# A change to a kernel

A Trainium2 kernel in raw Bass. Each change is traced through the code before it is run; then its result is given, and at the end why.

## The inputs

From the reference program:

~~~python
D_MODEL = 1024
BATCH = 1
SEQ = 256
DEPTH = 1
CONV_W = D_MODEL
CONV_K = 3
M_HEADS = 8
M_V = D_MODEL
M_DV = M_V // M_HEADS
M_DK = M_DV // 2
M_QK = M_HEADS * M_DK
QK_CONV_K = 4
CHUNK = 64
P_HEADS = 8
N_KEYS = 128
N_EXPERTS = N_KEYS * N_KEYS
P_TOPK = 16
P_DQ = 256
P_DKH = P_DQ // 2
P_BLOCK = 128
EPS = 1e-6
_IN_SIZES = (CONV_W, CONV_W, CONV_W, M_QK, M_QK, M_V, M_V, M_HEADS, M_HEADS, D_MODEL, D_MODEL)
IN_WIDTH = sum(_IN_SIZES)
SPLIT_IDX = tuple(int(s) for s in np.cumsum(_IN_SIZES)[:-1])
HEAD_DIM = 64
N_ATTN_HEADS = 8
ATTN_WIDTH = N_ATTN_HEADS * HEAD_DIM
LRU_WIDTH = D_MODEL - ATTN_WIDTH
N_LRU_BLOCKS = 8
LRU_BLOCK = LRU_WIDTH // N_LRU_BLOCKS
MIX_WIDTH = ATTN_WIDTH + LRU_WIDTH
IN_WIDTH_2 = 3 * ATTN_WIDTH + 2 * LRU_WIDTH
CONV_WIDTH = 4
LRU_C = 8.0
D_FF = 4 * D_MODEL
BLOCK_Q = 128
_drawn_inputs = setup_inputs
def setup_inputs(seed=0):
    out = dict(first_inputs(seed))
    for name, value in second_inputs(seed + 1).items():
        if name != "x":
            out[name + "_2"] = value
    return out
def setup_inputs(seed=0):
    import zlib
    import numpy as np
    out = dict(_drawn_inputs(seed))
    spreads = {}
    factors = {'norm1_pre': 2.814,
     'norm1_post': 3.609,
     'b_igate': 64.0,
     'mh_norm_w': 6.229,
     'norm2_post': 8.0,
     'norm1_g_2': 4.39,
     'conv_b_2': 6.39,
     'b_rg_2': 37.788,
     'b_ig_2': 31.492,
     'q_norm_g_2': 8.0,
     'k_norm_g_2': 8.0,
     'norm2_g_2': 9.342}
    for name, (base, spread) in spreads.items():
        noise = np.random.default_rng([zlib.crc32(name.encode()), seed]).standard_normal(out[name].shape)
        drawn = base * np.exp(spread * noise) if base else spread * noise
        out[name] = __import__('jax').numpy.asarray(drawn.astype(out[name].dtype))
    for name, factor in factors.items():
        out[name] = (out[name] * factor).astype(out[name].dtype)
    return out
~~~

## The kernel

This version passes the check below. Parts that the changes do not touch are left out, as marked.

~~~python
import numpy as np
import concourse.bass as bass
from concourse import mybir
from contextlib import ExitStack
def build_program(nc, A, out, dump=None):
    f32 = mybir.dt.float32
    bf16 = mybir.dt.bfloat16
    f32r = mybir.dt.float32r
    u32 = mybir.dt.uint32
    ALU = mybir.AluOpType
    AF = mybir.ActivationFunctionType
    AX = mybir.AxisListType
    EPS = 1e-6
    NEG = -1.0e30
    LOWEST = -3.4e38
    T, D = 256, 1024
    NS = 5
    NB = 3
    NG = 12
    ctx = ExitStack()
    def sem(name):
        return ctx.enter_context(nc.semaphore(name))
    class Queue:
        def __init__(self, name):
            self.sem = sem("s_" + name)
            self.n = 0
            self.seen = {}
            self.todo = []
        def wait(self, *tokens):
            for t in tokens:
                if t is not None and self.seen.get(id(t[0]), 0) < t[1]:
                    self.seen[id(t[0])] = t[1]
                    self.todo.append(lambda e, t=t: e.wait_ge(t[0], t[1]))
        def do(self, fn, *tokens):
            self.wait(*tokens)
            self.n += 1
            self.todo.append(lambda e: fn(e).then_inc(self.sem, 1))
            return (self.sem, self.n)
        def quiet(self, fn, *tokens):
            self.wait(*tokens)
            self.todo.append(fn)
    with ctx:
        def sb(name, shape, dt=f32):
            return ctx.enter_context(nc.sbuf_tensor(name, shape, dt))
        PE, DV, AC, PO, SP = [Queue(n) for n in ("pe", "dve", "act", "pool", "sp")]
        phase = [None]
        def next_phase():
            if phase[0] is not None:
                phase[0].close()
            phase[0] = ExitStack()
            ctx.push(phase[0])
        def ph(name, shape, dt=f32):
            return phase[0].enter_context(nc.sbuf_tensor(name, shape, dt))
# ... lines 54 to 64 left out
        ada = sb("ada", [128, 16])
        cs = sb("cs", [128, 8])
        sm = sb("sm", [128, 160])
        gb = sb("gb", [8, 2])
# ... lines 69 to 72 left out
        banks = [ctx.enter_context(nc.psum_tensor(f"bank{i}", [128, 512], f32)) for i in range(8)]
        class Banks:
            def __init__(self):
                self.at = 0
                self.held = [False] * 8
                self.after = [()] * 8
            def get(self):
                while self.held[self.at % 8]:
                    self.at += 1
                b = self.at % 8
                self.at += 1
                self.held[b] = True
                PE.wait(*self.after[b])
                return b, banks[b]
            def done(self, b, *tokens):
                self.held[b] = False
                self.after[b] = tokens
        PB = Banks()
        def mm(o, l, r, start, stop, *tokens, last=False, skip=False):
            kw = {"skip_group_check": True} if skip else {}
            f = lambda e: e.matmul(o, l, r, start=start, stop=stop, **kw)
            return PE.do(f, *tokens) if last else PE.quiet(f, *tokens)
        def tr(o, i, n, *tokens, last=False):
            f = lambda e: e.transpose(o, i, ident[0:n, 0:n])
            return PE.do(f, *tokens) if last else PE.quiet(f, *tokens)
        def dma(q, dst, src, s, *tokens):
            q.quiet(lambda e: e.dma_start(dst, src).then_inc(s, 16), *tokens)
        def pe_now():
            return (PE.sem, PE.n)
        def stt(q, o, a, s, b_, op0, op1, *tokens):
            return q.do(lambda e: e.scalar_tensor_tensor(out=o, in0=a, scalar=s, in1=b_, op0=op0, op1=op1), *tokens)
        def ts(q, o, a, s1, s2, op0, op1, *tokens):
            if s2 is None:
                return q.do(lambda e: e.tensor_scalar(o, a, s1, None, op0), *tokens)
            return q.do(lambda e: e.tensor_scalar(o, a, s1, s2, op0, op1), *tokens)
        def tt_(q, o, a, b_, op, *tokens):
            return q.do(lambda e: e.tensor_tensor(o, a, b_, op), *tokens)
        def act(o, i, f, *tokens, bias=0.0, scale=1.0, accum=None):
            kw = {}
            if accum is not None:
                kw["accum_out"] = accum
            if isinstance(bias, float) and bias == 0.0:
                return AC.do(lambda e: e.activation(o, i, f, scale=scale, **kw), *tokens)
            return AC.do(lambda e: e.activation(o, i, f, bias=bias, scale=scale, **kw), *tokens)
        def memset(q, t, v, *tokens):
            return q.do(lambda e: e.memset(t, v), *tokens)
        def lows(q, lo, src, hi, *tokens):
            return tt_(q, lo, src, hi.bitcast(f32), ALU.subtract, *tokens)
        def km(a, c0, n):
            return a.rearrange("(k p) c -> p k c", p=128)[:, :, c0:c0 + n]
        order = []
        chunk_of = []
        def plan(name, src, cuts=None):
            order.append((name, src))
            if cuts:
                for c in range(2):
                    chunk_of.append((name, len(order) - 1, c, cuts))
        def plan_f(name, w, c0, n):
            for j in range(n // 256):
                plan((name, j), km(w, c0 + 256 * j, 256), "cols")
        def plan_t(name, w, c0):
            for j in range(w.shape[0] // 512):
                plan((name, j), km(w[512 * j:512 * j + 512, :], c0, 512), "rows")
        W_IN = A["w_in"][0]
# ... lines 137 to 141 left out
        plan_t("v1", W_IN, 4608)
        rest = []
        for j in range(4):
            rest.append((("c", j), km(W_IN, 256 * j, 256)))
        for j in range(4):
            rest.append((("x", j), km(W_IN, 2048 + 256 * j, 256)))
        for j in range(4):
            rest.append((("b", j), km(W_IN, 1024 + 256 * j, 256)))
        for j in range(4):
            rest.append((("ga", j), km(W_IN, 6160 + 256 * j, 256)))
            rest.append((("wa", j), km(A["w_branch_a"][0], 256 * j, 256)))
        for j in range(4):
            rest.append((("o", j), km(W_IN, 5120 + 256 * j, 256)))
        for j in range(4):
            rest.append((("gm", j), km(W_IN, 7184 + 256 * j, 256)))
            rest.append((("wm", j), km(A["w_branch_m"][0], 256 * j, 256)))
        for i, (nm, src) in enumerate(rest):
            plan(nm, src, "cols")
            if i % 2:
                j, k0 = 4 + i // 4, 512 * (i // 2 % 2)
                plan(("ada", j, i // 2 % 2), km(A["w_ada"][0][k0:k0 + 512, :], 512 * j, 512))
        plan_t("wo0", A["w_out"][0], 0)
        plan_t("wo1", A["w_out"][0], 512)
        plan(("sk", 0), A["peer_subkeys"][0].rearrange("h c n d -> n (h c) d"))
# ... lines 166 to 177 left out
        at_of = {o[0]: i for i, o in enumerate(order)}
        ring_sem = [sem(f"s_ring{i}") for i in range(NS)]
        def slot(i):
            src = order[i][1]
            return ring[i % NS][:, 0:src.shape[1] * src.shape[2]].rearrange("p (k c) -> p k c", k=src.shape[1])
        def load(i, *tokens):
            if i < len(order):
                dma(SP, slot(i), order[i][1], ring_sem[i % NS], *tokens)
        def arrived(i):
            return (ring_sem[i % NS], 16 * (i // NS + 1))
        class Chunks:
            def __init__(self):
                self.split_at = 0
                self.at = 0
                self.used = [None] * NB
                self.tok = {}
# ... lines 194 to 214 left out
            def take(self, name):
                n = self.at
                self.at += 1
                assert chunk_of[n][0] == name, (chunk_of[n][0], name)
                while self.split_at < min(n + NB, len(chunk_of)):
                    self.split()
                hi, lo, th, tl = self.tok[n]
                PE.wait(th, tl)
                return n, hi, lo
            def done(self, n, t):
                self.used[n % NB] = t
        CH = Chunks()
        def rows(a):
            return a.rearrange("(r p) -> r p", p=128)
# ... lines 229 to 231 left out
        s_g = sem("s_g")
        s_if = sem("s_if")
# ... lines 234 to 250 left out
        hh = ph("hh", [128, 8, T], f32r)
        hl = ph("hl", [128, 8, T], f32r)
        yh = ph("yh", [128, 8, T], f32r)
        yl = ph("yl", [128, 8, T], f32r)
        pad = ph("pad", [128, 8, 260])
        cg = ph("cg", [128, 8, T])
        qkT = ph("qkT", [128, 8, T])
        vx = ph("vx", [128, 2, 8, 129])
        ya = ph("ya", [128, 8, T])
        xn = ph("xn", [128, 2, D])
        gates = ph("gates", [8, 4, T])
        ones8 = ph("ones8", [8, T])
        scr = ph("scr", [128, 1664])
        bc0 = ph("bc0", [128, D])
        accd = ph("accd", [128, 2, 512])
        nb = ph("nb", [128, D])
        sgt = ph("sgt", [128, 2, T])
        wif = ph("wif", [128, 8, 16])
        sel = ph("sel", [8, 8, 128])
        def select(t, pattern, base, cm, op, fill, *tokens):
            return PO.do(lambda e: e.affine_select(out=t, in_=t, compare_op=op, fill=fill, base=base,
                                                   pattern=pattern, channel_multiplier=cm), *tokens)
        t = memset(PO, ident[:, :], 0.0)
        T_id = select(ident[:, :], [[-1, 128]], 0, 1, ALU.not_equal, 1.0, t)
        t = memset(PO, sel[:, :, :], 0.0)
        T_sel = select(sel[:, :, :], [[-1, 8], [0, 128]], 0, 1, ALU.not_equal, 1.0, t)
        T_ones8 = memset(PO, ones8[:, :], 1.0)
        t = memset(PO, masks[:, :], 0.0)
        t = select(masks[:, 0:128], [[1, 128]], 0, -1, ALU.is_ge, NEG, t)
        T_masks = select(masks[:, 256:384], [[1, 128]], 0, -1, ALU.is_ge, NEG, t)
        t = memset(PO, tri[:, :, :], -1.0)
        T_tri = select(tri[:, 0, :], [[-1, 128]], 0, 1, ALU.is_ge, 0.0, t)
        T_iota = PO.do(lambda e: e.iota(iota16[:, :], pattern=[[1, 16]], base=0, channel_multiplier=0,
                                        allow_small_or_imprecise_dtypes=True))
        t = memset(PO, mneg[:, :], 0.0)
        T_mneg = select(mneg[:, :], [[1, 128]], 0, -1, ALU.is_gt, NEG, t)
        T_vo = memset(PO, vx[:, :, :, 128:129], 1.0)
        T_pad3 = memset(PO, pad[:, :, 0:3], 0.0)
        P1 = [(0, rows(A["norm1_post"][0])), (8, rows(A["mh_norm_w"][0])), (16, rows(A["norm2_pre"][0])),
              (24, rows(A["norm2_post"][0])), (32, rows(A["norm1_g_2"][0])),
              (40, A["conv_w_2"][0].rearrange("j (r p) -> (j r) p", p=128)), (56, rows(A["conv_b_2"][0])),
              (60, rows(A["b_rg_2"][0])), (64, rows(A["b_ig_2"][0])), (68, rows(A["lru_lambda_2"][0])),
              (72, rows(A["norm2_g_2"][0]))]
        dma(PO, wif[:, :, :], km(W_IN, 6144, 16), s_if)
        dma(PO, gb[:, 0:1], A["b_igate"].rearrange("a h -> h a"), s_g)
        dma(PO, gb[:, 1:2], A["b_fgate"].rearrange("a h -> h a"), s_g)
        for r0, src in P1:
            dma(PO, rows1[r0:r0 + src.shape[0], :], src, s_p1)
# ... lines 299 to 302 left out
        bc = [bc0[:, :], bcs[:, 1, :], bcs[:, 0, :], bcs[:, 2, :]]
        b, pb = PB.get()
        t = tr(pb[:, 0:120], rows0[0:120, :], 120, T_id, T_p0, last=True)
        T_pc0 = DV.do(lambda e, pb=pb: e.tensor_copy(pc0[:, :], pb[:, 0:120]), t)
        T_cs = AC.do(lambda e: e.activation(cs[:, :], pc0[:, 0:8], AF.Silu), T_pc0)
        PB.done(b, T_pc0)
        bada, n1pre, ca_w, cqk_w = pc0[:, 8:56], pc0[:, 56:64], pc0[:, 64:88], pc0[:, 88:120]
        mh_w = pc1[:, 8:16]
        cw2, cb2, brg, big, lam = pc1[:, 40:56], pc1[:, 56:60], pc1[:, 60:64], pc1[:, 64:68], pc1[:, 68:72]
        def rstd(n_out, ssq, tokens, cnt=1024.0):
            t = ts(DV, n_out, ssq, 1.0 / cnt, EPS, ALU.mult, ALU.add, *tokens)
            t = act(n_out, n_out, AF.Sqrt, t)
            return DV.do(lambda e: e.reciprocal(n_out, n_out), t)
        def row_rstd(a, junk, *tokens):
            t = act(junk, xs[:, a, :], AF.Square, *tokens, accum=sm[:, a:a + 1])
            return rstd(sm[:, 2 + a:3 + a], sm[:, a:a + 1], (t,))
        held = []
        def normed_x():
            for a in range(2):
                t = row_rstd(a, xn[:, a, :], T_x)
                tn = ts(DV, xn[:, a, :], xs[:, a, :], sm[:, 2 + a:3 + a], None, ALU.mult, None, t)
                for g in range(2):
                    b, pb = PB.get()
                    for f in range(4):
                        k = 4 * g + f
                        t = tr(pb[:, 128 * f:128 * f + 128], xn[:, a, 128 * k:128 * k + 128], 128, tn, last=(f == 3))
                    held.append((a, g, b, pb, t))
        for j in range(8):
            n = at_of[("adc", j)]
            w = slot(n)
            b, pb = PB.get()
            PE.wait(arrived(n), T_cs)
            for f in range(2):
                for k in range(8):
                    t = mm(pb[:, f:f + 1], w[:, k, 128 * f:128 * f + 128], cs[:, k:k + 1], k == 0, k == 7,
                           last=(f == 1 and k == 7))
            load(n + NS, t)
            T_ada = tt_(DV, ada[:, 2 * j:2 * j + 2], pb[:, 0:2], bada[:, 2 * j:2 * j + 2], ALU.add, t, T_pc0)
            PB.done(b, T_ada)
            if j == 3:
                normed_x()
        S1 = sm[:, 8:16]
        T_s1 = stt(DV, S1, ada[:, 8:16], 1.0, n1pre, ALU.add, ALU.mult, T_ada, T_pc0)
        PO.wait(T_s1)
        for j, o in enumerate((2, 3, 4, 5)):
            dma(PO, bc[j], A["b_ada"][0][1024 * o:1024 * o + 1024].partition_broadcast(128), s_bc[j])
        dma(PO, nb[:, :], A["norm1_post"][0].partition_broadcast(128), s_nb)
        T_h = []
        for a, g, b, pb, t in held:
            for f in range(4):
                k = 4 * g + f
                dst = cg[:, k, 128 * a:128 * a + 128]
                src = pb[:, 128 * f:128 * f + 128]
                if g:
                    e = act(dst, src, AF.Identity, t, T_s1, scale=S1[:, k:k + 1], bias=ada[:, k:k + 1])
                else:
                    e = ts(DV, dst, src, S1[:, k:k + 1], ada[:, k:k + 1], ALU.mult, ALU.add, t, T_s1)
            PB.done(b, e)
            T_h.append(e)
        T_hs = []
        for g in range(4):
            s_ = slice(2 * g, 2 * g + 2)
            t = act(hh[:, s_, :], cg[:, s_, :], AF.Copy, *T_h)
            t2 = lows(DV, hl[:, s_, :], cg[:, s_, :], hh[:, s_, :], t, *T_h)
            T_hs += [t, t2]
        def product(name, xh, xl_, tokens=(), tn=None):
            n, hi, lo = CH.take(name)
            b, pb = PB.get()
            PE.wait(*tokens)
            for k in range(8):
                mm(pb[:, 0:256], hi[:, k, :], xh[:, k, :], k == 0, False)
                mm(pb[:, 0:256], hi[:, k, :], xl_[:, k, :], False, False)
            for k in range(8):
                t = mm(pb[:, 0:256], lo[:, k, :], xh[:, k, :], False, k == 7, last=(k == 7))
            CH.done(n, t)
            return b, pb, t
        def token_product(name, xh, xl_, tokens=()):
            two = [PB.get(), PB.get()]
            PE.wait(*tokens)
            for j in range(2):
                for c in range(2):
                    n, hi, lo = CH.take((name, j))
                    for a in range(2):
                        o = two[a][1][:, :]
                        for kk in range(2):
                            k = 4 * j + 2 * c + kk
                            s_ = slice(128 * a, 128 * a + 128)
                            mm(o, xh[:, k, s_], hi[:, kk, :], k == 0, False)
                            mm(o, xh[:, k, s_], lo[:, kk, :], False, False)
                            t = mm(o, xl_[:, k, s_], hi[:, kk, :], False, k == 7, last=(kk == 1))
                        if a == 0:
                            t0 = t
                    CH.done(n, t)
            return [(two[0][0], two[0][1], t0), (two[1][0], two[1][1], t)]
        T_qk = []
        for half, name in enumerate(("q", "k")):
            for f in range(4):
                g = 4 * half + f
                b, pb, t = product((name, f // 2), hh, hl, T_hs)
                t = act(pad[:, g, 3:259], pb[:, 0:256], AF.Copy, t)
                PB.done(b, t)
                c_ = ts(DV, cg[:, g, :], pad[:, g, 0:256], cqk_w[:, g:g + 1], None, ALU.mult, None, t, T_pad3, *T_hs)
                for j in range(1, 4):
                    c_ = stt(DV, cg[:, g, :], pad[:, g, j:j + 256], cqk_w[:, 8 * j + g:8 * j + g + 1], cg[:, g, :],
                             ALU.mult, ALU.add, c_)
                T_qk.append(c_)
        T_qk = [act(qkT[:, :, :], cg[:, :, :], AF.Silu, *T_qk)]
        b, pb = PB.get()
        PE.wait((s_if, 16), *T_hs)
        for g in range(2):
            for k in range(8):
                for x_ in (hh, hl):
                    t = mm(pb[0:8, 256 * g:256 * g + 256], wif[:, k, 8 * g:8 * g + 8], x_[:, k, :].bitcast(f32),
                           k == 0 and x_ is hh, k == 7 and x_ is hl, last=(g == 1 and k == 7 and x_ is hl))
        G = lambda i: gates[:, i, :]
        t1 = ts(DV, G(0), pb[0:8, 0:256], gb[:, 0:1], None, ALU.add, None, t, (s_g, 32))
        t2 = ts(DV, G(1), pb[0:8, 256:512], gb[:, 1:2], None, ALU.add, None)
        PB.done(b, t2)
        t = act(G(2), G(1), AF.Abs, t2)
        t = act(G(2), G(2), AF.Exp, t, scale=-1.0)
        t = act(G(2), G(2), AF.Ln, t, bias=1.0)
        t = stt(DV, G(1), G(1), 0.0, G(2), ALU.min, ALU.subtract, t)
        t = DV.do(lambda e: e.tensor_tensor_scan(G(2), ones8[:, :], G(1), 0.0, ALU.mult, ALU.add), t, T_ones8)
        T_a = tt_(DV, G(0), G(0), G(2), ALU.subtract, t, t1)
        T_M = DV.do(lambda e: e.tensor_tensor_scan(G(1), G(0), G(0), 0.0, ALU.max, ALU.max), T_a)
        t = tt_(DV, G(2), G(1), G(2), ALU.add, T_M)
        T_nM = ts(DV, G(3), G(1), -1.0, None, ALU.mult, None, T_M)
        t_em = act(G(2), G(2), AF.Exp, t, scale=-1.0)
        aT = sm[:, 16:32]
        emT = sm[:, 32:48]
        T_v = []
        for j in range(2):
            for a, (b, pb, t) in enumerate(token_product(f"v{j}", hh, hl)):
                t = AC.do(lambda e, pb=pb, a=a, j=j: e.activation(
                    vx[:, a, 4 * j:4 * j + 4, 0:128], pb[:, :].rearrange("p (h c) -> p h c", h=4), AF.Copy), t)
                PB.done(b, t)
                T_v.append(t)
        b, pb = PB.get()
        for i in range(2):
            tr(pb[:, 8 * i:8 * i + 8], G(0)[:, 128 * i:128 * i + 128], 8, T_a)
        for i in range(2):
            t = tr(pb[:, 16 + 8 * i:24 + 8 * i], G(2)[:, 128 * i:128 * i + 128], 8, t_em, last=(i == 1))
        T_cols = DV.do(lambda e, pb=pb: e.tensor_copy(sm[:, 16:48], pb[:, 0:32]), t)
        PB.done(b, T_cols)
        b, pb = PB.get()
        t = tr(pb[:, 0:82], rows1[0:82, :], 82, T_p1, last=True)
        T_pc1 = DV.do(lambda e, pb=pb: e.tensor_copy(pc1[:, :], pb[:, 0:82]), t)
        PB.done(b, T_pc1)
# ... lines 451 to 458 left out
        def mlstm():
            ready = {}
            for hh_ in range(9):
                if hh_ < 8:
                    h = hh_
                    W, S = wbuf[h % 2], sbuf_[h % 2]
                    r0 = 64 * (h % 2)
                    qh, kh = qkT[r0:r0 + 64, h // 2, :], qkT[r0:r0 + 64, 4 + h // 2, :]
                    b1, p1 = PB.get()
                    t1 = mm(p1[:, 0:256], sel[:, h, :], G(3), True, True, T_nM, T_sel, last=True)
                    b2, p2 = PB.get()
                    PE.wait(*T_qk)
                    mm(p2[:, 0:256], kh[:, 0:128], qh, True, True)
                    t2 = mm(p2[:, 256:384], kh[:, 128:256], qh[:, 128:256], True, True, last=True)
                    t = stt(DV, W[:, 0:256], p1[:, 0:256], aT[:, h:h + 1], masks[:, 0:256], ALU.add, ALU.min,
                            t1, T_cols, T_masks)
                    t = stt(DV, W[:, 256:384], p1[:, 128:256], aT[:, 8 + h:9 + h], masks[:, 256:384], ALU.add, ALU.min)
                    PB.done(b1, t)
                    t = act(W, W, AF.Exp, t)
                    t = stt(DV, S, p2[:, 0:384], 0.125, W, ALU.mult, ALU.mult, t, t2, s_free[h % 2])
                    PB.done(b2, t)
                    ready[h] = t
                if hh_ >= 1:
                    h = hh_ - 1
                    S = sbuf_[h % 2]
                    b3, p3 = PB.get()
                    PE.wait(*T_v, T_vo, ready[h])
                    mm(p3[:, 0:129], S[:, 0:128], vx[:, 0, h, :], True, True)
                    mm(p3[:, 129:258], S[:, 128:256], vx[:, 0, h, :], True, False)
                    t = mm(p3[:, 129:258], S[:, 256:384], vx[:, 1, h, :], False, True, last=True)
                    s_free[h % 2] = t
                    d2 = dn.rearrange("p (a h) -> p a h", a=2)[:, :, h:h + 1]
                    e2 = emT.rearrange("p (a h) -> p a h", a=2)[:, :, h:h + 1]
                    dd = p3[:, 0:258].rearrange("p (a c) -> p a c", a=2)[:, :, 128:129]
                    t = stt(DV, d2, dd, -1.0, e2, ALU.mult, ALU.max, t)
                    t = tt_(DV, d2, dd, d2, ALU.max, t)
                    t = DV.do(lambda e, d2=d2: e.reciprocal(d2, d2), t)
                    for a in range(2):
                        r = dn[:, 8 * a + h:8 * a + h + 1]
                        n_ = p3[:, 129 * a:129 * a + 128]
                        act(hm[:, 8 * a + h, :], n_, AF.Copy, t, scale=r)
                        t3 = act(sq, n_, AF.Square, t, (AC.sem, AC.n), scale=r, accum=ssm[:, 8 * a + h:8 * a + h + 1])
                    PB.done(b3, t3)
                    T_hm.append(t3)
                yield
        M = mlstm()
        NBT = {0: (s_nb, 16)}
        acc_free = [None, None]
        ADA = {}
        def ada_rest():
            for sec in range(4):
                for half in range(2):
                    j = 4 + 2 * sec + half
                    acc = accd[:, j % 2, :]
                    for i in range(2):
                        n = at_of[("ada", j, i)]
                        w = slot(n)
                        for k in range(4):
                            sc = cs[:, 4 * i + k:4 * i + k + 1]
                            if i == 0 and k == 0:
                                t = ts(DV, acc, w[:, k, :], sc, None, ALU.mult, None, arrived(n), T_cs, acc_free[j % 2])
                            else:
                                t = stt(DV, acc, w[:, k, :], sc, acc, ALU.mult, ALU.add, arrived(n), t)
                        load(n + NS, t)
                        yield
                    b, pb = PB.get()
                    t = mm(pb[:, :], ones_f[:, :], acc, True, True, t, T_onesf, last=True)
                    acc_free[j % 2] = t
                    s_ = slice(512 * half, 512 * half + 512)
                    o = bc[sec][:, s_]
                    if sec == 2:
                        t = stt(DV, o, pb[:, :], 1.0, o, ALU.add, ALU.add, t, (s_bc[sec], 16))
                    else:
                        t = tt_(DV, o, pb[:, :], o, ALU.add, t, (s_bc[sec], 16))
                    PB.done(b, t)
                    if sec != 1:
                        t = tt_(DV, o, o, nb[:, s_], ALU.mult, t, NBT[0])
                    ADA[j] = t
                nxt = {0: "norm2_pre", 2: "norm2_post"}.get(sec)
                if nxt:
                    dma(PO, nb[:, :], A[nxt][0].partition_broadcast(128), s_nb, t)
                    NBT[0] = (s_nb, NBT[0][1] + 16)
        ones_f = ph("ones_f", [128, 128])
        T_onesf = memset(PO, ones_f[:, :], 1.0)
        R = ada_rest()
        def step(g):
            for _ in g:
                return
        T_c = []
        for f in range(8):
            b, pb, t = product(("c", f // 2), hh, hl)
            t = act(cg[:, f, :], pb[:, 0:256], AF.Copy, t, *T_qk)
            PB.done(b, t)
            T_c.append(t)
            if f % 4 == 3:
                step(R)
            step(M)
        T_pad2 = memset(PO, pad[:, :, 0:2], 0.0, *T_qk)
        T_u = []
        for g in range(8):
            b, pb, t = product(("x", g // 2), hh, hl)
            t = tt_(DV, pad[:, g, 2:258], pb[:, 0:256], cg[:, g, :], ALU.mult, t, T_c[g], *T_qk)
            PB.done(b, t)
            c_ = ts(DV, ya[:, g, :], pad[:, g, 0:256], ca_w[:, g:g + 1], None, ALU.mult, None, t, T_pad2)
            for k in range(1, 3):
                c_ = stt(DV, ya[:, g, :], pad[:, g, k:k + 256], ca_w[:, 8 * k + g:8 * k + g + 1], ya[:, g, :],
                         ALU.mult, ALU.add, c_)
            T_u.append(c_)
            if g % 4 == 3:
                step(R)
            step(M)
        T_ya = []
        for g in range(8):
            b, pb, t = product(("b", g // 2), hh, hl)
            t = tt_(DV, ya[:, g, :], pb[:, 0:256], ya[:, g, :], ALU.mult, t, T_u[g])
            PB.done(b, t)
            t = act(yh[:, g, :], ya[:, g, :], AF.Copy, t)
            T_ya.append(lows(PO, yl[:, g, :], ya[:, g, :], yh[:, g, :], t))
            if g % 4 == 3:
                step(R)
        for _ in M:
            pass
        rsm = sm[:, 80:96]
        t = rstd(rsm, ssm, (T_hm[-1],), 128.0)
        T_n = []
        for a in range(2):
            T_n.append(tt_(DV, hm[:, 8 * a:8 * a + 8, :], hm[:, 8 * a:8 * a + 8, :],
                           rsm[:, 8 * a:8 * a + 8].unsqueeze(2).to_broadcast([128, 8, 128]), ALU.mult, t))
        sg_free = [None, None]
        m1 = ya
        T_m1 = []
        def gated(gname, wname, f, xh, xl_, tokens):
            b, pb, t = product((gname, f // 2), hh, hl)
            tg = act(sgt[:, f % 2, :], pb[:, 0:256], AF.Sigmoid, t, sg_free[f % 2])
            PB.done(b, tg)
            return tg
        def branch(gname, wname, xh, xl_, tokens, out_):
            for j in range(4):
                tg = [gated(gname, wname, 2 * j + i, xh, xl_, tokens) for i in range(2)]
                for i in range(2):
                    f = 2 * j + i
                    b, pb, t = product((wname, j), xh, xl_, tokens)
                    t = tt_(DV, out_[:, f, :], pb[:, 0:256], sgt[:, f % 2, :], ALU.mult, t, tg[i], *tokens)
                    PB.done(b, t)
                    sg_free[f % 2] = t
                    yield f, t
        m1 = pad[:, :, 0:256]
        for f, t in branch("ga", "wa", yh, yl, T_ya, m1):
            T_m1.append(t)
            if f % 2:
                step(R)
        pe_a = pe_now()
        hp = []
        T_ym = []
        for h in range(8):
            b, pb, t = product(("o", h // 2), hh, hl)
            tg = act(sgt[:, h % 2, :], pb[:, 0:256], AF.Sigmoid, t, sg_free[h % 2])
            PB.done(b, tg)
            b, pb = PB.get()
            tr(pb[:, 0:128], hm[:, h, :], 128, T_n[0])
            t = tr(pb[:, 128:256], hm[:, 8 + h, :], 128, T_n[1], last=True)
            t = stt(DV, ya[:, h, :], pb[:, 0:256], mh_w[:, h:h + 1], sgt[:, h % 2, :], ALU.mult, ALU.mult,
                    t, tg, T_pc1, *T_ya)
            sg_free[h % 2] = t
            PB.done(b, t)
            t = act(yh[:, h, :], ya[:, h, :], AF.Copy, t, pe_a)
            T_ym += [t, lows(PO, yl[:, h, :], ya[:, h, :], yh[:, h, :], t, pe_a)]
            if h % 4 == 3:
                step(R)
        mix = qkT
        for f, t in branch("gm", "wm", yh, yl, T_ym, mix):
            T_mix = tt_(DV, mix[:, f, :], mix[:, f, :], m1[:, f, :], ALU.add, t, T_m1[f])
            if f % 2:
                step(R)
        t_mx = []
        for g in range(4):
            s_ = slice(2 * g, 2 * g + 2)
            t = act(hh[:, s_, :], mix[:, s_, :], AF.Copy, T_mix, pe_now())
            t_mx += [t, lows(DV, hl[:, s_, :], mix[:, s_, :], hh[:, s_, :], t, T_mix)]
        def add_normed(a, pair, bcr, tbc, jk, *tj):
            sq2 = sm[:, 120 + 4 * a:122 + 4 * a]
            r = sm[:, 122 + 4 * a:123 + 4 * a]
            for j, (b, pb, t) in enumerate(pair):
                t = act(jk[:, 512 * j:512 * j + 512], pb[:, :], AF.Square, t, *tbc, *tj, accum=sq2[:, j:j + 1])
            t = tt_(DV, r, sq2[:, 0:1], sq2[:, 1:2], ALU.add, t)
            t = rstd(r, r, (t,))
            res = []
            for j, (b, pb, _) in enumerate(pair):
                t2 = stt(DV, jk[:, 512 * j:512 * j + 512], pb[:, :], r, bcr[:, 512 * j:512 * j + 512], ALU.mult, ALU.mult, t)
                PB.done(b, t2)
                res.append(tt_(DV, xs[:, a, 512 * j:512 * j + 512], xs[:, a, 512 * j:512 * j + 512],
                               jk[:, 512 * j:512 * j + 512], ALU.add, t2))
            return res
        r0_ = token_product("wo0", hh, hl, t_mx)
        r1_ = token_product("wo1", hh, hl)
        for _ in R:
            pass
        jk = cg[:, :, :].rearrange("p a b -> p (a b)")
        T_x1 = [add_normed(a, (r0_[a], r1_[a]), bc[0], (ADA[4], ADA[5]), jk[:, 1024 * a:1024 * a + 1024])
                for a in range(2)]
        P1_END = (*T_x1[0], *T_x1[1], pe_now(), (PO.sem, PO.n), (AC.sem, AC.n))
        if dump is not None and dump[0] == "x1":
            dma(SP, out[0][0:128, :], xs[:, 0, :], s_x, *T_x1[0])
            dma(SP, out[0][128:256, :], xs[:, 1, :], s_x, *T_x1[1])
            SP.wait((s_x, 64))
        next_phase()
        h2t = ph("h2t", [128, 2, D])
# ... lines 666 to 674 left out
        h2h = sub.enter_context(nc.sbuf_tensor("h2h", [128, 8, T], f32r))
        h2l = sub.enter_context(nc.sbuf_tensor("h2l", [128, 8, T], f32r))
# ... lines 677 to 710 left out
        def scores(a, g, *tokens):
            b, pb = PB.get()
            PE.wait(*T_sk, *T_q)
            for f in range(4):
                t = mm(pb[:, 128 * f:128 * f + 128], qT[:, 4 * g + f, 128 * a:128 * a + 128], skT[:, 4 * g + f, :],
                       True, True, last=(f == 3))
            t = act(sct[:, 4 * g:4 * g + 4, :], pb[:, :].rearrange("p (a b) -> p a b", a=4), AF.Copy, t, *tokens)
            PB.done(b, t)
            return t
# ... lines 720 to 733 left out
        def gather(table, idx, *tokens):
            n = g_n[0]
            g_n[0] += 1
            s = n % NG
            PO.quiet(lambda e: e.indirect_dma_start(
                out=gbuf[:, s, :], out_offset=None, in_=table,
                in_offset=bass.IndirectOffsetOnAxis(ap=idx, axis=0)).then_inc(g_sem[s], 16), *g_free[s], *tokens)
            return s, (g_sem[s], 16 * (n // NG + 1))
# ... lines 742 to 805 left out
        def dot(n, k):
            a, h = its[n]
            s, tg = gather(u_t, ei[:, a, 16 * h + k:16 * h + k + 1], routed[n][0])
            o = gbuf[:, s, :]
            z = za[:, n % 2, k:k + 1]
            t = DV.do(lambda e: e.tensor_tensor_reduce(o, o, h2t[:, a, :], 1.0, 0.0, ALU.mult, ALU.add, z),
                      tg, T_h2, a_done[n % 2])
            g_free[s] = (t,)
            t_dot[n] = t
        def weight(n):
            _, t_r, ex, sme = routed[n]
            z, av = za[:, n % 2, 0:16], za[:, n % 2, 16:32]
            t = act(av, z, AF.Gelu_apprx_tanh, t_dot[n], v_done[n % 2])
            a_done[n % 2] = stt(DV, av, av, sme, ex, ALU.mult, ALU.mult, t, t_r)
        v_done = [None, None]
        dg_n = [0]
        dg_free = [None] * 4
        def combine(n, k, acc):
            a, h = its[n]
            s, tg = gather(v_t, ei[:, a, 16 * h + k:16 * h + k + 1])
# ... lines 826 to 828 left out
            td = act(d, ident[:, :], AF.Copy, a_done[n % 2], dg_free[i], scale=za[:, n % 2, 16 + k:17 + k])
            PE.wait(tg, td)
            for j in range(2):
                t = mm(acc[j][1][:, :], d, gbuf[:, s, 512 * j:512 * j + 512], h == 0 and k == 0, h == 7 and k == 15,
# ... lines 833 to 846 left out
        acc = None
# ... lines 848 to 868 left out
        if dump is not None and dump[0] == "x2":
            dma(SP, out[0][0:128, :], xs[:, 0, :], s_x, *T_x2[0])
            dma(SP, out[0][128:256, :], xs[:, 1, :], s_x, *T_x2[1])
            SP.wait((s_x, 64))
        next_phase()
        h3h = ph("h3h", [128, 8, T], f32r)
# ... lines 875 to 877 left out
        def ph(name, shape, dt=f32):
            return inner.enter_context(nc.sbuf_tensor(name, shape, dt))
# ... lines 880 to 903 left out
        def scaled_norm(a, g, tx, *free):
            t = row_rstd(a, xn3[:, a, :], *tx, *free)
            return stt(DV, xn3[:, a, :], xs[:, a, :], sm[:, 2 + a:3 + a], g, ALU.mult, ALU.mult, t, T_n2)
# ... lines 907 to 928 left out
        for a, (b, pb, t) in enumerate(token_product("v2", h3h, h3l)):
# ... lines 930 to 1004 left out
        AT = attention()
# ... lines 1006 to 1009 left out
        t2 = act(l3, l2, AF.Ln, t)
# ... lines 1011 to 1015 left out
        t2 = ts(DV, l0, lam, -1.0, 0.0, ALU.mult, ALU.max, t)
# ... lines 1017 to 1033 left out
        t1 = act(tmp[:, :, :], rg[:, :, :], AF.Tanh, t_la)
        t_e = act(rg[:, :, :], rg[:, :, :], AF.Exp, t1)
        T_gl = []
        def gl_product(f):
            b, pb, t = product(("gl", f // 2), h3h, h3l)
            t = DV.do(lambda e: e.tensor_copy(gl[:, f, :], pb[:, 0:256]), t)
            PB.done(b, t)
            T_gl.append(t)
# ... lines 1042 to 1071 left out
        r0_ = token_product("wp0", mxh, mxl, T_mx)
# ... lines 1073 to 1104 left out
        for g in range(32):
            n, hi, lo = CH.take(("dn", g // 2))
            PE.wait(T_g[g])
            for a in range(2):
                l_h, l_l = gh[:, g, 128 * a:128 * a + 128], gl_[:, g, 128 * a:128 * a + 128]
# ... lines 1110 to 1125 left out
        if dump is None:
            SP.wait((s_out, 64))
        block = ctx.enter_context(nc.Block())
        @block.sync
        def _(e):
            for f in SP.todo:
                f(e)
        @block.tensor
        def _(e):
            for f in PE.todo:
                f(e)
        @block.scalar
        def _(e):
            for f in AC.todo:
                f(e)
        @block.vector
        def _(e):
            for f in DV.todo:
                f(e)
        @block.gpsimd
        def _(e):
            for f in PO.todo:
                f(e)
_INS = ["x", "c", "w_ada", "b_ada", "norm1_pre", "norm1_post", "w_in", "conv_a_w", "conv_qk_w", "b_igate",
# ... lines 1150 to 1152 left out
def kernel(**inputs):
# ... lines 1154 to 1157 left out
    for name in _INS:
        a = np.ascontiguousarray(inputs[name])
        arrays[f"in_{name}"] = a
        aps[name] = nc.dram_tensor(f"in_{name}", a.shape, mybir.dt.from_np(a.dtype), kind="ExternalInput").ap()
    out = nc.dram_tensor("out_x", (1, 256, 1024), mybir.dt.float32, kind="ExternalOutput").ap()
# ... lines 1163 to 1166 left out
~~~

## The check

Each version is built for the chip and then run in the instruction-level simulator with its race detector on. The run must end, and the outputs must be finite and agree with the reference within bounds. A version can fail by a data race, a semaphore race, a deadlock, NaN or inf, wrong values, a read of memory that it has not written, or a refusal by the build. The simulator fills memory that was never written with NaN and refuses most reads of bytes that still belong to an earlier tile. The race detector takes semaphore waits and drains, with what follows from them, as order. Queue order serves between TensorE's matmuls and transposes, except in the row-tile case below; on another engine it does not order a compute instruction's write after an earlier compute instruction's read, whatever the distance. It also counts as data races, when nothing orders them, two engines on one PSUM bank and 32-partition quadrant, reads included; two matmuls from different row tiles of one tiling mode into one bank and quadrant; and two Pool instructions in which different Q7 cores both read or both write the same 16 partitions, the cores being counted from each operand's start partition. A wait on an engine's compute instruction covers its earlier compute instructions. Most reads of SBUF or PSUM bytes last written under another tensor's name are refused, padding included.

## Change 1, to the kernel above

~~~diff
--- before.py
+++ after.py
@@ -155,6 +155,7 @@
         for j in range(4):
             rest.append((("gm", j), km(W_IN, 7184 + 256 * j, 256)))
             rest.append((("wm", j), km(A["w_branch_m"][0], 256 * j, 256)))
+        rest[-8:] = rest[-8::2] + rest[-7::2]
         for i, (nm, src) in enumerate(rest):
             plan(nm, src, "cols")
             if i % 2:
@@ -267,6 +268,7 @@
         sgt = ph("sgt", [128, 2, T])
         wif = ph("wif", [128, 8, 16])
         sel = ph("sel", [8, 8, 128])
+        ones_f = ph("ones_f", [128, 128])
         def select(t, pattern, base, cm, op, fill, *tokens):
             return PO.do(lambda e: e.affine_select(out=t, in_=t, compare_op=op, fill=fill, base=base,
                                                    pattern=pattern, channel_multiplier=cm), *tokens)
@@ -274,6 +276,7 @@
         T_id = select(ident[:, :], [[-1, 128]], 0, 1, ALU.not_equal, 1.0, t)
         t = memset(PO, sel[:, :, :], 0.0)
         T_sel = select(sel[:, :, :], [[-1, 8], [0, 128]], 0, 1, ALU.not_equal, 1.0, t)
+        T_onesf = memset(PO, ones_f[:, :], 1.0)
         T_ones8 = memset(PO, ones8[:, :], 1.0)
         t = memset(PO, masks[:, :], 0.0)
         t = select(masks[:, 0:128], [[1, 128]], 0, -1, ALU.is_ge, NEG, t)
@@ -284,6 +287,8 @@
                                         allow_small_or_imprecise_dtypes=True))
         t = memset(PO, mneg[:, :], 0.0)
         T_mneg = select(mneg[:, :], [[1, 128]], 0, -1, ALU.is_gt, NEG, t)
+        T_wz = memset(PO, yh[:, :, 16:136], 0.0)
+        T_wz = memset(PO, yl[:, :, 16:136], 0.0)
         T_vo = memset(PO, vx[:, :, :, 128:129], 1.0)
         T_pad3 = memset(PO, pad[:, :, 0:3], 0.0)
         P1 = [(0, rows(A["norm1_post"][0])), (8, rows(A["mh_norm_w"][0])), (16, rows(A["norm2_pre"][0])),
@@ -327,20 +332,30 @@
                         k = 4 * g + f
                         t = tr(pb[:, 128 * f:128 * f + 128], xn[:, a, 128 * k:128 * k + 128], 128, tn, last=(f == 3))
                     held.append((a, g, b, pb, t))
-        for j in range(8):
-            n = at_of[("adc", j)]
-            w = slot(n)
-            b, pb = PB.get()
-            PE.wait(arrived(n), T_cs)
-            for f in range(2):
-                for k in range(8):
-                    t = mm(pb[:, f:f + 1], w[:, k, 128 * f:128 * f + 128], cs[:, k:k + 1], k == 0, k == 7,
-                           last=(f == 1 and k == 7))
-            load(n + NS, t)
-            T_ada = tt_(DV, ada[:, 2 * j:2 * j + 2], pb[:, 0:2], bada[:, 2 * j:2 * j + 2], ALU.add, t, T_pc0)
-            PB.done(b, T_ada)
-            if j == 3:
+        acc_free = [None, None]
+        b, pb = PB.get()
+        for j in range(0, 8, 2):
+            acc = [accd[:, i, 0:256] for i in range(2)]
+            ns = [at_of[("adc", j + i)] for i in range(2)]
+            tt2 = [None, None]
+            for k in range(8):
+                for i in range(2):
+                    w = slot(ns[i])[:, k, :]
+                    if k == 0:
+                        tt2[i] = ts(DV, acc[i], w, cs[:, 0:1], None, ALU.mult, None, arrived(ns[i]), T_cs, acc_free[i])
+                    else:
+                        tt2[i] = stt(DV, acc[i], w, cs[:, k:k + 1], acc[i], ALU.mult, ALU.add, tt2[i])
+            for i in range(2):
+                load(ns[i] + NS, tt2[i])
+                for f in range(2):
+                    c = 2 * (j + i) + f
+                    t = mm(pb[:, c:c + 1], acc[i][:, 128 * f:128 * f + 128], ones_f[:, 0:1], True, True, tt2[i],
+                           T_onesf, last=True)
+                acc_free[i] = t
+            if j == 4:
                 normed_x()
+        T_ada = tt_(DV, ada[:, :], pb[:, 0:16], bada[:, 0:16], ALU.add, t, T_pc0)
+        PB.done(b, T_ada)
         S1 = sm[:, 8:16]
         T_s1 = stt(DV, S1, ada[:, 8:16], 1.0, n1pre, ALU.add, ALU.mult, T_ada, T_pc0)
         PO.wait(T_s1)
@@ -376,7 +391,7 @@
                 t = mm(pb[:, 0:256], lo[:, k, :], xh[:, k, :], False, k == 7, last=(k == 7))
             CH.done(n, t)
             return b, pb, t
-        def token_product(name, xh, xl_, tokens=()):
+        def token_product(name, xh, xl_, tokens=(), per_k=None):
             two = [PB.get(), PB.get()]
             PE.wait(*tokens)
             for j in range(2):
@@ -386,6 +401,8 @@
                         o = two[a][1][:, :]
                         for kk in range(2):
                             k = 4 * j + 2 * c + kk
+                            if per_k:
+                                PE.wait(*per_k[k])
                             s_ = slice(128 * a, 128 * a + 128)
                             mm(o, xh[:, k, s_], hi[:, kk, :], k == 0, False)
                             mm(o, xh[:, k, s_], lo[:, kk, :], False, False)
@@ -407,27 +424,35 @@
                              ALU.mult, ALU.add, c_)
                 T_qk.append(c_)
         T_qk = [act(qkT[:, :, :], cg[:, :, :], AF.Silu, *T_qk)]
-        b, pb = PB.get()
-        PE.wait((s_if, 16), *T_hs)
+        t = act(yh[:, :, 0:16], wif[:, :, :], AF.Copy, (s_if, 16))
+        t2 = lows(PO, yl[:, :, 0:16], wif[:, :, :], yh[:, :, 0:16], t)
+        gb_, gp = PB.get()
+        PE.wait(t, t2, T_wz, *T_hs)
         for g in range(2):
+            c_ = slice(8 * g, 8 * g + 128)
+            o = gp[:, 256 * g:256 * g + 256]
             for k in range(8):
-                for x_ in (hh, hl):
-                    t = mm(pb[0:8, 256 * g:256 * g + 256], wif[:, k, 8 * g:8 * g + 8], x_[:, k, :].bitcast(f32),
-                           k == 0 and x_ is hh, k == 7 and x_ is hl, last=(g == 1 and k == 7 and x_ is hl))
+                mm(o, yh[:, k, c_], hh[:, k, :], k == 0, False)
+                mm(o, yh[:, k, c_], hl[:, k, :], False, False)
+                t = mm(o, yl[:, k, c_], hh[:, k, :], False, k == 7, last=(k == 7))
+        t_gates = t
+        t_wz = t
+        def gate_rows():
+            t1 = ts(DV, G(0), gp[0:8, 0:256], gb[:, 0:1], None, ALU.add, None, t_gates, (s_g, 32))
+            t2 = ts(DV, G(1), gp[0:8, 256:512], gb[:, 1:2], None, ALU.add, None)
+            PB.done(gb_, t2)
+            t = act(G(2), G(1), AF.Abs, t2)
+            t = act(G(2), G(2), AF.Exp, t, scale=-1.0)
+            t = act(G(2), G(2), AF.Ln, t, bias=1.0)
+            t = stt(DV, G(1), G(1), 0.0, G(2), ALU.min, ALU.subtract, t)
+            t = DV.do(lambda e: e.tensor_tensor_scan(G(2), ones8[:, :], G(1), 0.0, ALU.mult, ALU.add), t, T_ones8)
+            T_a = tt_(DV, G(0), G(0), G(2), ALU.subtract, t, t1)
+            T_M = DV.do(lambda e: e.tensor_tensor_scan(G(1), G(0), G(0), 0.0, ALU.max, ALU.max), T_a)
+            t = tt_(DV, G(2), G(1), G(2), ALU.add, T_M)
+            T_nM = ts(DV, G(3), G(1), -1.0, None, ALU.mult, None, T_M)
+            t_em = act(G(2), G(2), AF.Exp, t, scale=-1.0)
+            return T_a, T_nM, t_em
         G = lambda i: gates[:, i, :]
-        t1 = ts(DV, G(0), pb[0:8, 0:256], gb[:, 0:1], None, ALU.add, None, t, (s_g, 32))
-        t2 = ts(DV, G(1), pb[0:8, 256:512], gb[:, 1:2], None, ALU.add, None)
-        PB.done(b, t2)
-        t = act(G(2), G(1), AF.Abs, t2)
-        t = act(G(2), G(2), AF.Exp, t, scale=-1.0)
-        t = act(G(2), G(2), AF.Ln, t, bias=1.0)
-        t = stt(DV, G(1), G(1), 0.0, G(2), ALU.min, ALU.subtract, t)
-        t = DV.do(lambda e: e.tensor_tensor_scan(G(2), ones8[:, :], G(1), 0.0, ALU.mult, ALU.add), t, T_ones8)
-        T_a = tt_(DV, G(0), G(0), G(2), ALU.subtract, t, t1)
-        T_M = DV.do(lambda e: e.tensor_tensor_scan(G(1), G(0), G(0), 0.0, ALU.max, ALU.max), T_a)
-        t = tt_(DV, G(2), G(1), G(2), ALU.add, T_M)
-        T_nM = ts(DV, G(3), G(1), -1.0, None, ALU.mult, None, T_M)
-        t_em = act(G(2), G(2), AF.Exp, t, scale=-1.0)
         aT = sm[:, 16:32]
         emT = sm[:, 32:48]
         T_v = []
@@ -437,6 +462,8 @@
                     vx[:, a, 4 * j:4 * j + 4, 0:128], pb[:, :].rearrange("p (h c) -> p h c", h=4), AF.Copy), t)
                 PB.done(b, t)
                 T_v.append(t)
+            if j == 0:
+                T_a, T_nM, t_em = gate_rows()
         b, pb = PB.get()
         for i in range(2):
             tr(pb[:, 8 * i:8 * i + 8], G(0)[:, 128 * i:128 * i + 128], 8, T_a)
@@ -503,22 +530,27 @@
                 yield
         M = mlstm()
         NBT = {0: (s_nb, 16)}
-        acc_free = [None, None]
         ADA = {}
         def ada_rest():
             for sec in range(4):
                 for half in range(2):
                     j = 4 + 2 * sec + half
                     acc = accd[:, j % 2, :]
+                    tc = [None, None]
                     for i in range(2):
                         n = at_of[("ada", j, i)]
                         w = slot(n)
                         for k in range(4):
                             sc = cs[:, 4 * i + k:4 * i + k + 1]
-                            if i == 0 and k == 0:
-                                t = ts(DV, acc, w[:, k, :], sc, None, ALU.mult, None, arrived(n), T_cs, acc_free[j % 2])
-                            else:
-                                t = stt(DV, acc, w[:, k, :], sc, acc, ALU.mult, ALU.add, arrived(n), t)
+                            for c in range(2):
+                                s_ = slice(256 * c, 256 * c + 256)
+                                if i == 0 and k == 0:
+                                    tc[c] = ts(DV, acc[:, s_], w[:, k, s_], sc, None, ALU.mult, None, arrived(n), T_cs,
+                                               acc_free[j % 2])
+                                else:
+                                    tc[c] = stt(DV, acc[:, s_], w[:, k, s_], sc, acc[:, s_], ALU.mult, ALU.add,
+                                                arrived(n), tc[c])
+                        t = tc[1]
                         load(n + NS, t)
                         yield
                     b, pb = PB.get()
@@ -538,8 +570,6 @@
                 if nxt:
                     dma(PO, nb[:, :], A[nxt][0].partition_broadcast(128), s_nb, t)
                     NBT[0] = (s_nb, NBT[0][1] + 16)
-        ones_f = ph("ones_f", [128, 128])
-        T_onesf = memset(PO, ones_f[:, :], 1.0)
         R = ada_rest()
         def step(g):
             for _ in g:
@@ -572,7 +602,7 @@
             b, pb, t = product(("b", g // 2), hh, hl)
             t = tt_(DV, ya[:, g, :], pb[:, 0:256], ya[:, g, :], ALU.mult, t, T_u[g])
             PB.done(b, t)
-            t = act(yh[:, g, :], ya[:, g, :], AF.Copy, t)
+            t = act(yh[:, g, :], ya[:, g, :], AF.Copy, t, t_wz)
             T_ya.append(lows(PO, yl[:, g, :], ya[:, g, :], yh[:, g, :], t))
             if g % 4 == 3:
                 step(R)
@@ -585,28 +615,23 @@
             T_n.append(tt_(DV, hm[:, 8 * a:8 * a + 8, :], hm[:, 8 * a:8 * a + 8, :],
                            rsm[:, 8 * a:8 * a + 8].unsqueeze(2).to_broadcast([128, 8, 128]), ALU.mult, t))
         sg_free = [None, None]
-        m1 = ya
         T_m1 = []
-        def gated(gname, wname, f, xh, xl_, tokens):
-            b, pb, t = product((gname, f // 2), hh, hl)
-            tg = act(sgt[:, f % 2, :], pb[:, 0:256], AF.Sigmoid, t, sg_free[f % 2])
-            PB.done(b, tg)
-            return tg
-        def branch(gname, wname, xh, xl_, tokens, out_):
-            for j in range(4):
-                tg = [gated(gname, wname, 2 * j + i, xh, xl_, tokens) for i in range(2)]
-                for i in range(2):
-                    f = 2 * j + i
-                    b, pb, t = product((wname, j), xh, xl_, tokens)
-                    t = tt_(DV, out_[:, f, :], pb[:, 0:256], sgt[:, f % 2, :], ALU.mult, t, tg[i], *tokens)
-                    PB.done(b, t)
-                    sg_free[f % 2] = t
-                    yield f, t
         m1 = pad[:, :, 0:256]
-        for f, t in branch("ga", "wa", yh, yl, T_ya, m1):
-            T_m1.append(t)
-            if f % 2:
-                step(R)
+        for j in range(4):
+            tg = []
+            for i in range(2):
+                b, pb, t = product(("ga", j), hh, hl)
+                t = act(sgt[:, i, :], pb[:, 0:256], AF.Sigmoid, t, sg_free[i])
+                PB.done(b, t)
+                tg.append(t)
+            for i in range(2):
+                f = 2 * j + i
+                b, pb, t = product(("wa", j), yh, yl, T_ya)
+                t = tt_(DV, m1[:, f, :], pb[:, 0:256], sgt[:, i, :], ALU.mult, t, tg[i], *T_ya)
+                PB.done(b, t)
+                sg_free[i] = t
+                T_m1.append(t)
+            step(R)
         pe_a = pe_now()
         hp = []
         T_ym = []
@@ -626,15 +651,25 @@
             if h % 4 == 3:
                 step(R)
         mix = qkT
-        for f, t in branch("gm", "wm", yh, yl, T_ym, mix):
-            T_mix = tt_(DV, mix[:, f, :], mix[:, f, :], m1[:, f, :], ALU.add, t, T_m1[f])
-            if f % 2:
+        T_sg = []
+        for f in range(8):
+            b, pb, t = product(("gm", f // 2), hh, hl)
+            t = act(cg[:, f, :], pb[:, 0:256], AF.Sigmoid, t)
+            PB.done(b, t)
+            T_sg.append(t)
+            if f % 4 == 3:
                 step(R)
+        pe_h = pe_now()
         t_mx = []
-        for g in range(4):
-            s_ = slice(2 * g, 2 * g + 2)
-            t = act(hh[:, s_, :], mix[:, s_, :], AF.Copy, T_mix, pe_now())
-            t_mx += [t, lows(DV, hl[:, s_, :], mix[:, s_, :], hh[:, s_, :], t, T_mix)]
+        for f in range(8):
+            b, pb, t = product(("wm", f // 2), yh, yl, T_ym)
+            t = tt_(DV, mix[:, f, :], pb[:, 0:256], cg[:, f, :], ALU.mult, t, T_sg[f])
+            PB.done(b, t)
+            t = tt_(DV, mix[:, f, :], mix[:, f, :], m1[:, f, :], ALU.add, t, T_m1[f])
+            t2 = act(hh[:, f, :], mix[:, f, :], AF.Copy, t, pe_h)
+            t_mx.append((t2, lows(PO, hl[:, f, :], mix[:, f, :], hh[:, f, :], t2, t, pe_h)))
+            if f % 4 == 3:
+                step(R)
         def add_normed(a, pair, bcr, tbc, jk, *tj):
             sq2 = sm[:, 120 + 4 * a:122 + 4 * a]
             r = sm[:, 122 + 4 * a:123 + 4 * a]
@@ -649,7 +684,7 @@
                 res.append(tt_(DV, xs[:, a, 512 * j:512 * j + 512], xs[:, a, 512 * j:512 * j + 512],
                                jk[:, 512 * j:512 * j + 512], ALU.add, t2))
             return res
-        r0_ = token_product("wo0", hh, hl, t_mx)
+        r0_ = token_product("wo0", hh, hl, per_k=t_mx)
         r1_ = token_product("wo1", hh, hl)
         for _ in R:
             pass
~~~

### Trace

1. Hunks in order, without judgement.
- `rest[-8:]` is reordered: four `gm` items, then four `wm`. This touches `order`, `chunk_of` and the ring slots.
- `ones_f` and its memset move to the start of the phase.
- Pool memsets columns 16:136 of `yh` and `yl` (f32r).
- The `adc` products become DVE multiply-adds into `accd[:, i, 0:256]` plus matmuls against `ones_f[:, 0:1]`, in one bank, 16 columns.
- `token_product` gains `per_k`.
- The gate product uses `yh`/`yl` as a padded 128-column stationary operand. `gate_rows` is deferred until after `v0`.
- `ada_rest` splits columns in halves; `acc_free` is shared.
- `t_wz` is added before `yh` is rewritten.
- `branch`/`gated` are unrolled; `gm` sigmoids go to `cg`; `hh`/`hl` are rebuilt per f, with `hl` on Pool.

2. Reorder. `rest` has 32 entries. `rest[-8::2]` is gm0..3 and `rest[-7::2]` is wm0..3, so the lengths agree. Consumption is eight `("gm", f // 2)`, then eight `("wm", f // 2)`, two chunks per item, which meets the assert in `take`. An `ada` item follows each pair. In the old order, four chunks (gm j, wm j) came before each `step(R)`. Now four chunks (gm0, gm1) come before the step at f=3, then f=7, then the same for wm. The steps total 2+2+2+4+2+2+2 = 16, as before. Each `load(n + NS, t)` therefore falls at the same place relative to the chunk takes, and no new ring deadlock appears. `split` itself is left out.

3. `adc` loop, j=0. `acc = [accd[:,0,0:256], accd[:,1,0:256]]`. At k=0 the `ts` waits `arrived(ns[i])`, `T_cs` and `acc_free[i]` = None. Each later `stt` waits its own `tt2[i]`, so the read-after-write on DVE has a semaphore. `load(ns[i] + NS, tt2[i])` waits for the last read of the slot, and that wait covers the earlier ones. DVE waited on the ring semaphore before `tt2[i]`, so the next increment is ordered after the wait. The matmuls wait `tt2[i]` and `T_onesf`. At j=2, `acc_free[i]` holds the PE token, so overwriting `acc` is ordered. At j=6 the columns are 12..15.

4. Is the arithmetic the same? `acc[p, col]` is the sum over k of w times `cs[p,k]`; the matmul sums over partitions into `pb[col, c]` with c = 2(j+i)+f. That matches the old column layout, and `bada[:, 0:16]` fits. Each matmul has start=True, which clears written-bits over the bank but not data, by the Trainium skill's PSUM page. No column accumulates over two matmuls, so nothing is lost. `T_ada` reads after the last matmul.

5. `normed_x` at j=4 is a function, so its `b, pb, t` are local and the outer bank is not replaced. Held banks are one plus four of eight, so `get` still finds one. `T_s1` and the `held` loop wait the single `T_ada`.

6. `yh`/`yl` as gate weights. Who writes columns 0:136? Columns 16:136 come from the memsets, and the second `T_wz` covers the first. Columns 0:16 come from `act(yh[:, :, 0:16], wif, ..., (s_if, 16))` and the Pool `lows`. PE waits `t, t2, T_wz, *T_hs`. Slices are 0:128 for g=0 and 8:136 for g=1, all written. Pool reads `wif` after `t`, which itself follows `s_if`, so the DMA is ordered transitively. Rows 0:8 of each half are columns 8g..8g+7 of `wif`, as before.

7. Gate bank: g=0 starts once at k=0 and stops at k=7; then g=1 starts and clears bits while g=0 is complete. `t_gates` is g=1's last matmul. The bank `gb_` stays held through `token_product("v0")`, which needs two more. DVE reads it after `t_gates`, and `PB.done(gb_, t2)` follows the reads. `G` is bound before `gate_rows` is called. Its results are returned before the transposes that use `T_a` and `t_em`.

8. Could a memset of an f32r tile be refused? The printed memsets that pass go to tiles visibly f32 (`sel`, `ones8`, `vx`) or to tiles whose dtype is not shown. Pool already writes f32r through `lows(PO, yl...)`. The Trainium skill does not say how memset treats this dtype. It remains a residual doubt, not a fault shown by the code.

9. Rewriting `yh` in the `b` loop: ACT waits `t_wz`, a PE token after the last gate read. PE had waited both `T_wz` and the Pool `lows`, so those accesses precede as well. The Pool `lows` into `yl` waits that ACT token, so `yl` is covered too.

10. `ada_rest`: `tc[0]` and `tc[1]` chain by halves with `arrived(n)`. `t = tc[1]` is the later DVE instruction and covers `tc[0]` for the load and for the matmul. At j=4, `acc_free[0]` is the last `adc` PE token. The list is the same object, since the second initialisation is removed.

11. `cg` as sigmoid buffer: `act(cg[:, f, :], pb, Sigmoid, t)` waits only PE. The latest earlier DVE reads of `cg` are the `x`-loop products. ACT already waited, in the `b` loop, on a DVE token that itself waits `T_u[g]`; with g=7 that is past all eight reads. The write-after-read is ordered. Later `jk` aliases `cg`: ACT's `act(hh[:, f, :], ..., t, pe_h)` waited the DVE add after each `cg` read, so the Square writes are ordered.

12. `mix` over `qkT`: the `*T_ym` tokens are gone, but the product token `t` is a later PE count than the mLSTM matmuls that read `qkT`. The add waits its DVE predecessor and `T_m1[f]`.

13. `hh`/`hl` rewrite: `pe_h` is taken after the last `gm` product, the last reader of the old halves; `wm` reads `yh`/`yl`. Pool `lows` waits `t2, t, pe_h`. Would `wo0` start early? `PE.wait(*per_k[k])` precedes every matmul with that k, for k = 4j+2c+kk = 0..7. `wo1` follows on the same queue. `P1_END` includes Pool and ACT counts.

14. The unrolled ga/wa loop: `sg_free[i]` guards `sgt`; writes to `m1` wait all `T_ya`, after the `pad` reads. Whether left-out lines still name `gated` or `branch` is not visible.

15. Space: `ones_f` only moves inside the same phase, and no buffer grows.

16. Weighing: no unordered access, unwritten byte or wrong index was found. The riskiest new access is the early use of `yh`/`yl` as gate weights, then their rewrite; `PE.wait(t, t2, T_wz, *T_hs)` and the `t_wz` token close it. The f32r memset is the main remaining doubt, as a build refusal. The forecast is a pass.

Verdict before the run: it passes the check (chance of passing: 81 in 100).

### Result

The version was refused by the build.

~~~text
AssertionError: memset: ap has dtype dt.float32r, which MEMSET cannot write (the compiler back end fails NEFF generation with NCC_IXCG864, an ISA check); memset a float32 bitcast of the access pattern instead, ap.bitcast(dt.float32), which fills it with the constant's float32 bits (a float32r matmul truncates the low 12 mantissa bits of whatever the tile holds)
  line 1180, in build_program: @block.gpsimd
  line 1183, in _: f(e)
  line 37, in <lambda>: self.todo.append(lambda e: fn(e).then_inc(self.sem, 1))
  line 118, in <lambda>: return q.do(lambda e: e.memset(t, v), *tokens)
~~~

## Trying a fix

Step 8 named this fault as its residual doubt. The message settles it: `MEMSET` cannot write `dt.float32r`, and the two `T_wz` memsets pass columns 16:136 of `yh` and `yl`, both f32r tiles. A repair must hand each memset an f32 view, `bitcast(f32)`, of those bytes; zero needs no rounding.

~~~diff
--- before.py
+++ after.py
@@ -288,6 +288,6 @@
         t = memset(PO, mneg[:, :], 0.0)
         T_mneg = select(mneg[:, :], [[1, 128]], 0, -1, ALU.is_gt, NEG, t)
-        T_wz = memset(PO, yh[:, :, 16:136], 0.0)
-        T_wz = memset(PO, yl[:, :, 16:136], 0.0)
+        T_wz = memset(PO, yh[:, :, 16:136].bitcast(f32), 0.0)
+        T_wz = memset(PO, yl[:, :, 16:136].bitcast(f32), 0.0)
         T_vo = memset(PO, vx[:, :, :, 128:129], 1.0)
         T_pad3 = memset(PO, pad[:, :, 0:3], 0.0)
~~~

Both memsets now present an f32 access pattern over the same bytes, as `lows` already does with `hi.bitcast(f32)` on sliced tiles. Counts, tokens and space are unchanged. The remaining risk is a second fault behind the build refusal: a matmul whose f32r operand was written as f32 may be refused, or an ordering in the rewritten loops may be missing. The traced waits look complete, so a pass is more likely. Chance of passing: 77 in 100.

The patched version passed the check.

The run confirms that both bitcasts clear the refusal and that the rest of the change passes this check; it was not run on a chip, and no hunk was tested alone. The patch cures the fault, adds no wait and gives up nothing. "A repair must hand each memset an f32 view" is too strong: another instruction that may write float32r could supply the zeros. No other printed memset has a target shown as f32r.

## Why change 1 failed

The rule comes from the builder's message: MEMSET takes no float32r output, and a slice keeps its tile's dtype. It is a limit of the instruction, so the dtype that the access pattern presents decides the case, and the bytes written do not. In the printed lines before the change, `yh` and `yl` were filled by an activation and by `lows`; the gate product read the f32 tile `wif` eight columns at a time, so it needed no zero padding.

On a chip. The build refuses this version, so no program exists and nothing reaches a chip.

The trace in hindsight. Step 8 went wrong. It asked "Could a memset of an f32r tile be refused?", observed that printed memsets go to tiles "visibly f32" or of undisplayed dtype, and step 16 then left the matter as a doubt under a forecast of a pass. That Pool "already writes f32r through `lows(PO, yl...)`" is true, but it concerns `tensor_tensor`; no printed line showed MEMSET writing f32r.

The f32r declarations of `yh` and `yl` stand in print, so the new pairing of instruction and dtype could be seen. The refusal itself is a builder rule, which the message gives. The patched version changes only the dtype that the two memsets present.

Step 2's total holds: the printed steps of `R` before the change are 2+2+2+4+2+4 = 16, and after it 2+2+2+4+2+2+2 = 16. Step 10 is loose in one phrase: `acc_free[0]` is the token of the last `adc` matmul that reads `accd[:, 0, 0:256]`, and the matmuls of i=1 follow it; the order that it needs still holds. Step 11's order holds by the `b` loop's waits, as it says.

To carry over. When a change adds a memset, read the dtype that its access pattern presents, which is the tile's declared dtype unless a bitcast changes it: MEMSET is refused on a float32r pattern, even where another instruction on the same engine writes that tile, and is accepted on a float32 bitcast of it.
